# A change to a kernel

A Trainium2 kernel in raw Bass. Each change is traced through the code before it is run; then its result is given, and at the end why.

## The inputs

From the reference program:

~~~python
D_MODEL = 1024
BATCH = 1
SEQ = 128
DEPTH = 1
DEC_BATCH = 1
DEC_SEQ = 1024
PAST_LEN = 128
GRID_W = 64
D_FOURIER = 512
N_FOURIER_GROUPS = 8
FOURIER_GROUP = D_FOURIER // N_FOURIER_GROUPS
D_RWKV = D_MODEL - D_FOURIER
HEAD_SIZE = 64
N_RWKV_HEADS = D_RWKV // HEAD_SIZE
DECAY_LORA = 64
ICLR_LORA = 64
GATE_LORA = 128
D_RWKV_IN = 3 * D_RWKV + 2 * DECAY_LORA + 2 * ICLR_LORA + GATE_LORA
D_IN = D_FOURIER + D_RWKV_IN
D_FF = 2816
N_MOD = 9
RMS_EPS = 1e-6
GN_EPS = 64e-5
kernel_name = 'hybrid_fnet_rwkv7_diffusion_step'
_drawn_inputs = setup_inputs
def setup_inputs(seed: int = 0) -> dict:
    key = jax.random.key(seed)
    ks = jax.random.split(key, 32)
    f32 = jnp.float32
    def nrm(k, shape, s):
        return jax.random.normal(k, shape, f32) * s
    def unif(k, shape, lo, hi):
        return jax.random.uniform(k, shape, f32, lo, hi)
    L = DEPTH
    st_shape = (DEC_BATCH, DEPTH, N_RWKV_HEADS, HEAD_SIZE, HEAD_SIZE)
    return {
        'x_prompt': nrm(ks[0], (BATCH, SEQ, D_MODEL), 1.0),
        'x_sample': nrm(ks[1], (DEC_BATCH, DEC_SEQ, D_MODEL), 1.0),
        'state_fwd': nrm(ks[2], st_shape, 0.5),
        'state_bwd': nrm(ks[3], st_shape, 0.5),
        'c': nrm(ks[4], (DEC_BATCH, D_MODEL), 1.0),
        'c_ctx': nrm(ks[5], (D_MODEL,), 1.0),
        'w_mod': nrm(ks[6], (L, D_MODEL, N_MOD * D_MODEL), 0.5 * D_MODEL ** -0.5),
        'b_mod': nrm(ks[7], (L, N_MOD * D_MODEL), 0.02),
        'norm_g': 1.0 + nrm(ks[8], (L, 3, D_MODEL), 0.05),
        'ffn_w_gate': nrm(ks[9], (L, 2, D_MODEL, D_FF), D_MODEL ** -0.5),
        'ffn_w_up': nrm(ks[10], (L, 2, D_MODEL, D_FF), D_MODEL ** -0.5),
        'ffn_w_down': nrm(ks[11], (L, 2, D_FF, D_MODEL), D_FF ** -0.5),
        'w_in': nrm(ks[12], (L, D_MODEL, D_IN), D_MODEL ** -0.5),
        'shift_mu': unif(ks[13], (L, D_RWKV_IN), 0.2, 0.8),
        'decay_w0': unif(ks[14], (L, 2, D_RWKV), -6.0, -1.0),
        'decay_w2': nrm(ks[15], (L, 2, DECAY_LORA, D_RWKV), 0.5 * DECAY_LORA ** -0.5),
        'iclr_a0': nrm(ks[16], (L, 2, D_RWKV), 0.1),
        'iclr_a2': nrm(ks[17], (L, 2, ICLR_LORA, D_RWKV), 0.5 * ICLR_LORA ** -0.5),
        'gate_g2': nrm(ks[18], (L, GATE_LORA, D_RWKV), GATE_LORA ** -0.5),
        'k_k': 0.85 + nrm(ks[19], (L, D_RWKV), 0.05),
        'k_a': 1.0 + nrm(ks[20], (L, D_RWKV), 0.05),
        'r_k': nrm(ks[21], (L, D_RWKV), 0.1),
        'ln_x_w': 1.0 + nrm(ks[22], (L, D_RWKV), 0.05),
        'ln_x_b': nrm(ks[23], (L, D_RWKV), 0.02),
        'w_out': nrm(ks[24], (L, D_MODEL, D_MODEL), D_MODEL ** -0.5),
        'final_norm': 1.0 + nrm(ks[25], (D_MODEL,), 0.05),
    }
def setup_inputs(seed=0):
    import zlib
    import numpy as np
    out = dict(_drawn_inputs(seed))
    spreads = {}
    factors = {'state_fwd': 8.0, 'state_bwd': 8.0, 'ln_x_w': 8.0, 'ln_x_b': 34.479}
    for name, (base, spread) in spreads.items():
        noise = np.random.default_rng([zlib.crc32(name.encode()), seed]).standard_normal(out[name].shape)
        drawn = base * np.exp(spread * noise) if base else spread * noise
        out[name] = jnp.asarray(drawn.astype(out[name].dtype))
    for name, factor in factors.items():
        out[name] = (out[name] * factor).astype(out[name].dtype)
    return out
~~~

## The kernel

This version passes the check below. Parts that the changes do not touch are left out, as marked.

~~~python
from contextlib import ExitStack
from itertools import count
import numpy as np
import concourse.bass as bass
from concourse import mybir
ALU = mybir.AluOpType
ACT = mybir.ActivationFunctionType
F32 = mybir.dt.float32
F32R = mybir.dt.float32r
BF16 = mybir.dt.bfloat16
P = 128
D = 1024
# ... lines 13 to 17 left out
NC = 3
CW = T // NC
# ... lines 20 to 26 left out
HS = 64
NCH = T // HS
SCH = TS // HS
BI = 16
NZ = 15
DECAY = float(np.exp(-0.5))
RMS_EPS = 1e-6
GN_EPS = 64e-5
PRM = {}
for _name, _n in (("c", 8), ("c_ctx", 8), ("norm_g", 24), ("final_norm", 8), ("shift_mu", 15), ("w0", 8), ("a0", 8),
                  ("k_k", 4), ("k_a", 4), ("r_k", 4), ("ln_w", 4), ("ln_b", 4)):
    PRM[_name] = sum(n for _, n in PRM.values()), _n
NPRM = sum(n for _, n in PRM.values())
C_ID, C_MASK, C_ONE, C_BLK, C_CLS, C_OFF = 0, 128, 384, 512, 640, 644
# ... lines 41 to 63 left out
class Steps:
    def __init__(self, sem, names):
        self.sem, self.names, self.n = sem, list(names), 0
        self.count = {name: i + 1 for i, name in enumerate(self.names)}
        assert len(self.count) == len(self.names)
    def did(self, name, ins):
        assert self.names[self.n] == name, (self.names[self.n], name)
        self.n += 1
        ins.then_inc(self.sem, 1)
    def wait(self, eng, name):
        eng.wait_ge(self.sem, self.count[name])
# ... lines 75 to 77 left out
    def sem(self, name):
        s = self.ctx.enter_context(self.nc.semaphore(name))
        self.sems.append(s)
        return s
# ... lines 82 to 98 left out
def keep_clock(pe, sb, out, columns, n=1):
    for _ in range(n):
        pe.matmul(out[:, 0:columns], sb["cst"][:, C_ID:C_ID + P], sb["cst"][:, 0:columns], start=True, stop=True)
# ... lines 102 to 114 left out
        pe_t = Steps(pe_s, ["prm", "bias"] + [f"x{n}" for n in range(2 * NT)])
        dve_t = Steps(dve_s, ["prm", "bias"] + [f"x{n}" for n in range(0, 2 * NT, 2)])
        act_t = Steps(act_s, [f"x{n}" for n in range(1, 2 * NT, 2)])
# ... lines 118 to 163 left out
                dve_t.did("prm", dve.tensor_copy(sb["prm"][:, :], ps[:, 6, 0:NPRM]))
                pe_t.wait(dve, "bias")
                dve_t.did("bias", dve.tensor_copy(sb["bmod"][:, :], ps[:, 7, 0:NMOD * KD]))
# ... lines 167 to 179 left out
        turned, quad_copied, own, done = st.sem("turned"), st.sem("quad_copied"), st.sem("own"), st.sem("done")
# ... lines 181 to 241 left out
                steps = Steps(done, ["bias", "sc", "g", "h0", "h2"])
                steps.did("bias", dve.tensor_tensor(mod[:, :, :], mod[:, :, :],
                                                    sb["bmod"][:, :].unsqueeze(2).to_broadcast([P, NMOD * KD, 2]), ALU.add))
# ... lines 245 to 251 left out
                    last = dve.tensor_tensor(m, m, sb["prm"][:, at + i * KD:at + (i + 1) * KD].unsqueeze(2)
                                             .to_broadcast([P, KD, 2]), ALU.mult)
# ... lines 254 to 258 left out
        self.sb, self.i, self.h_hi, self.h_lo, self.inv, self.ps, self.stats, self.banks = \
            sb, i, h_hi, h_lo, inv, ps, stats, banks
        self.sq, self.nrm, self.acc = tmp
        self.final = h_lo is None
        self.pe_t = Steps(st.sem("norm_pe"), [f"{n}{c}" for c in range(NC) for n in ("sum", "wide")])
        self.act_t = Steps(st.sem("norm_act"), [
            *self.names("sq", 0, 0, KD), *self.names("sq", 1, 0, KD // 2), "sqrt0", *self.names("sq", 1, KD // 2, KD),
            *self.hi(0, 0, 3), "sqrt1", *self.hi(0, 3, KD),
            *[x for k in range(4) for x in (*self.names("sq", 2, 2 * k, 2 * k + 2), *self.hi(1, k, k + 1))],
            *self.hi(1, 4, 6), "sqrt2", *self.hi(1, 6, KD), *self.hi(2, 0, KD)])
        self.dve_t = Steps(st.sem("norm_dve"), [
            *self.names("acc", 0, 1, KD), *self.names("acc", 1, 1, KD // 2), "ms0", *self.names("acc", 1, KD // 2, KD),
            "inv0", "wide0", *self.chunk(0, 0, 2), "ms1", *self.chunk(0, 2, 4), "inv1", *self.chunk(0, 4, 5), "wide1",
            *self.chunk(0, 5, KD + 1),
            *[x for k in range(4) for x in (*self.names("acc", 2, max(1, 2 * k), 2 * k + 2), *self.chunk(1, k, k + 1))],
            *self.chunk(1, 4, 6), "ms2", *self.chunk(1, 6, 7), "inv2", *self.chunk(1, 7, 8), "wide2",
            *self.chunk(1, 8, KD + 1), *self.chunk(2, 0, KD + 1)])
    @staticmethod
    def names(name, c, first, last):
        return [f"{name}{c}_{k}" for k in range(first, last)]
# ... lines 279 to 322 left out
        inv = self.inv[:, c * NC:(c + 1) * NC]
# ... lines 324 to 354 left out
        cols = slice(c * NC, (c + 1) * NC)
# ... lines 356 to 358 left out
        inv = self.inv[:, c * NC:(c + 1) * NC]
# ... lines 360 to 365 left out
    def dve_head(self, dve):
        self.dve_sums(dve, 0, 1, KD)
        self.dve_sums(dve, 1, 1, KD // 2)
        self.dve_mean(dve, 0)
        self.dve_sums(dve, 1, KD // 2, KD)
        self.dve_inverse(dve, 0)
        self.dve_widen(dve, 0)
# ... lines 373 to 380 left out
        rstd, x = self.ps[:, self.banks[c], 0:CW], self.sb["x"]
# ... lines 382 to 410 left out
    G0, U0, G1, U1, D0, D1 = range(UNITS)
# ... lines 412 to 490 left out
                def split(g, u):
                    act.wait_ge(raw_in[u % RAW], (g * 2 + (u // RAW + 1)) * 16)
                    act.activation(w_hi[:, u, :], raw[:, u % RAW, :], ACT.Copy).then_inc(w_hi_s, 1)
# ... lines 494 to 529 left out
                def split(g, u):
                    dve.wait_ge(w_hi_s, g * UNITS + (u + 1))
                    dve.tensor_tensor(w_lo[:, u, :], raw[:, u % RAW, :], w_hi[:, u, :].bitcast(F32), ALU.subtract)\
                       .then_inc(w_lo_s, 1)
# ... lines 534 to 682 left out
                mt = Steps(mu_s, ["m0", "m1", "m2", "m3", "one", "up", "down"])
# ... lines 684 to 744 left out
        pe_t = Steps(st.sem("pe_s"), ["p0", "p1", "h"] + TOK + ["prompt", "mid"] + [f"{n}{j}" for j in range(NP) for n in "SC"])
        dve_t = Steps(st.sem("dve_s"), ["zero", "first", "e", "o"] + [n for n in TOK if n[0] == "e"] + ["mid"] +
                      [f"{n}{j}" for j in range(NP) for n in ("plus", "minus")])
        act_t = Steps(st.sem("act_s"), ["p0", "p1", "h"] + [n for n in TOK if n[0] == "o"] + ["prompt"] +
                      [f"S{j}" for j in range(NP)])
# ... lines 750 to 855 left out
        act_t = Steps(st.sem("act_s"), ["w0", "w1"] + [f"m{k}" for k in range(KD)] + [f"w{o}" for o in range(2, KD)])
        dve_t = Steps(st.sem("dve_s"), ["w0", "w1"] + [f"m{k}" for k in range(KD)] +
                      [n for o in range(KD) for n in [f"x{o}_{c}" for c in range(NC)] + [f"w{o + 2}"] * (o + 2 < KD)])
        pe_t = Steps(st.sem("pe_s"), [f"o{o}_{c}" for o in range(KD) for c in range(NC)])
# ... lines 860 to 939 left out
        self.reset = sbuf("reset", [P, T], BF16)
        self.w2, self.a2, self.g2 = sbuf("w2", [P, P]), sbuf("a2", [P, P]), sbuf("g2", [P, P])
        self.pp = sbuf("pp", [P, 10])
        self.pn = sbuf("pn", [P, 10])
        self.kk = sbuf("kk", [P, T])
        self.sq = sbuf("sq", [P, T])
        self.bonus = sbuf("bonus", [P, T])
        self.inv = sbuf("inv", [P, 2 * NT])
        self.rkv = sbuf("rkv", [P, 3, T])
        self.ar = sbuf("ar", [P, 2, 2, T])
        self.bk = sbuf("bk", [P, 2, NCH, 2, HS])
        self.gr = sbuf("gr", [P, 2, 2, NCH, 2 * HS])
        self.bt = sbuf("bt", [P, 2, NCH, P])
        self.sv = sbuf("sv", [P, 2, 2, NCH, HS])
        wt = sbuf("wt", [P, 2, 2, NCH, HS])
        self.work = sbuf("work", [P, 6144])
        self.pc = sbuf("pc", [P, 2, NCH])
        self.m = sbuf("m", [P, 2, 2, HS])
        self.mp = sbuf("mp", [P, 2, HS])
        self.m0 = sbuf("m0", [P, 2, HS])
        self.st = sbuf("st", [P, 2, HS])
# ... lines 961 to 964 left out
        self.sw, self.ai = [[w[:, n * T:(n + 1) * T] for n in (m, m + 1)] for m in (0, 2)]
        self.e1, self.e2 = [[g[:, n * T:(n + 1) * T] for n in (m, m + 1)] for m in (4, 6)]
def by_chunk(t):
    return t.rearrange("p (c n) -> p c n", c=NCH)
def reverse(t, d):
    return t[:, ::-1] if d else t
def head_sums(pe, sb, ps, x, tiles=range(NT)):
    for t in tiles:
        last = pe.matmul(ps[:, 2 * t:2 * t + 2], x[:, t * P:(t + 1) * P], sb["cst"][:, C_BLK:C_BLK + P:HS],
                         start=True, stop=True)
    return last
def spread(pe, sb, ps, wide, c):
    for t in range(NC):
        last = pe.matmul(ps[:, t * P:(t + 1) * P], wide[:, (c * NC + t) * P:(c * NC + t + 1) * P],
                         sb["cst"][:, C_ID:C_ID + P], start=True, stop=True)
    return last
# ... lines 981 to 992 stand in the diff
        self.io, self.sb, self.rw, self.zd, self.p, self.ps = io, sb, rw, zd, p, ps
# ... lines 994 to 1007 stand in the diff
        return self.rw.pn[:, PP[name]:PP[name] + 1]
    def sync(self, sp):
        rw, cols = self.rw, bass.ds(self.p * P, P)
        for n in (1, 0, 2):
            sp.dma_start(rw.rkv[:, n, :], self.zd[bass.ds(self.p + NP * n, 1), :, :].rearrange("a p t -> p (a t)"))\
              .then_inc(self.z_in[n], 16)
        for dst, name, sem in ((rw.w2, "decay_w2", self.w_in[0]), (rw.a2, "iclr_a2", self.w_in[1])):
            sp.dma_start(dst[:, :], self.io[name][0].rearrange("d i n -> (d i) n")[:, cols]).then_inc(sem, 16)
    def pe(self, pe, i):
        rw = self.rw
# ... lines 1018 to 1039 left out
    def act(self, act, i):
        rw, t = self.rw, self.act_t
        if i == 0:
            act.wait_ge(self.z_in[1], 16)
            self.dve_t.wait(act, "ka1")
            t.did("kraw", act.activation(rw.kk[:, :], rw.rkv[:, 1, :], ACT.Identity, scale=self.par("k_k")))
            t.wait(act, "kraw")
            t.did("sq", act.activation(rw.sq[:, :], rw.kk[:, :], ACT.Square))
        for name in self.act_names(i):
            if name == "sqrt":
# ... lines 1050 to 1109 stand in the diff
        lora_in, lora_s, ones = st.sem("lora_in"), st.sem("lora_s"), st.sem("ones")
        zeros, zeros_out = st.sem("zeros"), st.sem("zeros_out")
        prep = Prep(st, io, sb, rw, zd, 0, ps)
        with st.block() as block:
# ... lines 1114 to 1139 left out
            def _(dve):
                dve.memset(rw.reset[:, :], 1.0).then_inc(ones, 1)
# ... lines 1142 to 1149 stand in the diff
    inv = rw.mp[:, 0, 0:2 * NT]
    par = lambda n: rw.pp[:, PP[n]:PP[n] + 1]
    with Stage(nc) as st, nc.psum_tensor(fresh("p_ps"), [P, 8, 512], F32) as ps:
        lo, hi = ps[:, 0:3, 0:CW], ps[:, 3:6, 0:CW]
        pe_t = Steps(st.sem("pe_s"), ["mean", "gate", "var", "rstd"])
        dve_t = Steps(st.sem("dve_s"), ["y", "centre", "var", "inv", "wide", "norm", "bonus", "gate"])
        act_t = Steps(st.sem("act_s"), ["sq", "sqrt", "affine"])
# ... lines 1157 to 1200 left out
                dve_t.did("bonus", dve.tensor_tensor(y, y, rw.bonus[:, :], ALU.add))
                pe_t.wait(dve, "gate")
                dve_t.wait(dve, "bonus")
                dve_t.did("gate", dve.tensor_tensor(b3(y), hi, b3(y), ALU.mult))
# ... lines 1205 to 1208 left out
def rw_pair(nc, io, sb, rw, zd, md, nd, ud, utd, p, done, more):
    GC, NU = 3, 6
    NG, NB, LANES = NCH // GC, NCH // NU, 2 * 2 * NCH
    G1 = 2 * NG
    rows_of = [slice(HS * h, HS * h + HS) for h in range(2)]
    work, ident = rw.work, sb["cst"][:, C_ID:C_ID + P]
    rkv = rw.rkv[:, :, :].rearrange("p n t -> p (n t)")
# ... lines 1216 to 1223 left out
    at = rw.bk[:, :, :, 0, :]
    y, yb, rows = rw.y[:, :], work[:, 2 * T:3 * T], rw.kk[:, :]
    cols = lambda t, c: t[:, c * CW:(c + 1) * CW]
    norm_inv = rw.mp[:, 0, 0:2 * NT]
    par = lambda n: rw.pp[:, PP[n]:PP[n] + 1]
    order = [list(range(SCH, NCH)) + list(range(SCH)), list(range(NCH - 1, SCH - 1, -1)) + list(range(SCH - 1, -1, -1))]
    NPC = NCH - SCH
    SD = [(i, d) for i in range(NCH) for d in range(2)]
# ... lines 1232 to 1238 stand in the diff
    jobs += many("u", 0, 0, 2 * NB) + many("f", 1, 0, NB) + many("z", 1, 0, NB) + many("y", 0, 0, NB) + post("gate", NC)
    jobs += many("b", 1, 0, NG) + many("w", 1, 0, NB) + many("a", 1, 0, NB) + many("q", 1, 0, NB) + many("rkk", 0, 0, NC)
    jobs += many("x", 1, 0, NB) + many("u", 1, 0, 2 * NB) + many("y", 1, 0, NB)
    name = lambda k, d, n: f"{k}{d}_{n}"
    on_act = lambda k, d, n: k in ("n", "v", "s", "b", "a", "z", "f", "q", "y") or k == "u" and n % 2 == 0
# ... lines 1244 to 1261 stand in the diff
    act_names += act_of("u", 0) + act_of("f", 1) + act_of("z", 1) + names("affine", 0, 0, NC * done) + act_of("y", 0)
    act_names += act_of("b", 1) + act_of("a", 1) + act_of("q", 1) + act_of("u", 1) + act_of("y", 1)
    with Stage(nc) as st, nc.psum_tensor(fresh("g_ps"), [P, 8, 512], F32) as ps:
        pe_t = Steps(st.sem("pe_s"), [name(*job) for job in jobs])
        dve_t = Steps(st.sem("dve_s"), dve_names)
        act_t = Steps(st.sem("act_s"), act_names)
        pool_t = Steps(st.sem("pool_s"), ["zero", "one"])
        n_out, n_in, u_out, u_in, t_out, t_in = ([st.sem(f"{n}{d}") for d in range(2)]
# ... lines 1270 to 1280 stand in the diff
            if on_act(k, d, n):
# ... lines 1282 to 1284 left out
        with st.block() as block:
            @block.sync
            def _(sp):
# ... lines 1288 to 1318 left out
                if done:
                    pe_t.wait(sp, name("gate", 0, NC - 1))
                sp.dma_start(rw.g2[:, :], io["gate_g2"][0][:, bass.ds(p * P, P)]).then_inc(g_in, 16)
                if done:
                    dve_t.wait(sp, name("gate", 0, NC - 1))
                    sp.dma_start(md[bass.ds(p + (NP - 1), 1), :, :].rearrange("a p t -> p (a t)"), y).then_inc(y_out, 16)
                if more:
                    pe_t.wait(sp, name("x", 1, NB - 1))
                    dve_t.wait(sp, name("rkk", 0, NC - 1))
# ... lines 1328 to 1336 stand in the diff
                    sp.wait_ge(u_in[d], 16)
# ... lines 1338 to 1343 left out
            def _(pool):
                both = work[0:LANES, 2 * T + 1024:2 * T + 2048]
# ... lines 1346 to 1361 left out
            def _(pe):
# ... lines 1363 to 1368 left out
                def pair(k, d, q, count, one):
                    for j in range(count):
                        for h in range(2):
                            ins = one(ps[:, bank[k, d, 2 * q + h], :], rows_of[h], h, q * count + j, j)
                            if j == count - 1:
                                pe_t.did(name(k, d, 2 * q + h), ins)
                for n, (k, d, q) in enumerate(jobs):
# ... lines 1376 to 1437 left out
                    elif k == "y":
                        copied(pe, "x", d, q)
# ... lines 1440 to 1449 stand in the diff
                    elif k == "rstd":
                        dve_t.wait(pe, "wide")
# ... lines 1452 to 1455 left out
                for job in jobs[-8:]:
                    copied(pe, *job)
# ... lines 1458 to 1465 stand in the diff
                    spe_t.did(f"S{i}_{d}", last)
                def m_part(i, d):
# ... lines 1468 to 1500 stand in the diff
                six = out.rearrange("p (c n) -> p c n", c=NU)
                cs = slice(q * NU, (q + 1) * NU)
# ... lines 1503 to 1532 left out
            def _(dve):
                did = dve_t.did
                def ends(d):
                    act_t.wait(dve, f"P{d}")
                    did(f"pc{d}", dve.tensor_copy(rw.pc[:, d, :], rw.e1[d][:, 0 if d else HS - 1::HS]))
                def read(d):
                    start = slice(HS - 1, HS) if d else slice(0, 1)
                    here, before = (slice(0, HS - 1), slice(1, HS)) if d else (slice(1, HS), slice(0, HS - 1))
                    a, k = by_chunk(rw.ar[:, d, 0, :]), by_chunk(rw.kk[:, :])
                    did(f"first{d}", dve.tensor_copy(a[:, :, start], k[:, :, start]))
                    did(f"A{d}", dve.tensor_tensor(a[:, :, here], k[:, :, here], by_chunk(rw.e1[d])[:, :, before], ALU.mult))
                def write(d, n):
                    if n == 0:
                        act_t.wait(dve, f"iP{d}")
                    did(f"{'BK'[n]}{d}", dve.tensor_tensor(rw.bk[:, d, :, n, :], rw.bk[:, d, :, n, :], by_chunk(rw.e2[d]), ALU.mult))
                def receive(d):
                    did(f"R{d}", dve.tensor_tensor(rw.ar[:, d, 1, :], rw.rkv[:, 0, :], rw.e1[d], ALU.mult))
                def outside(d):
                    mask = sb["cst"][:, C_OFF + d * HS:C_OFF + (d + 1) * HS].unsqueeze(1).to_broadcast([P, NU, HS])
                    for q in range(NB):
                        act_t.wait(dve, name("n", d, q))
                        did(name("n", d, q), dve.tensor_tensor(
                            noff[d][:, q * NU:(q + 1) * NU, :],
                            ps[:, bank["n", d, q], 0:NU * HS].rearrange("p (c n) -> p c n", c=NU), mask, ALU.mult))
                def masked(d, q):
                    g, h = divmod(q, 2)
                    pe_t.wait(dve, name("g", d, q))
                    mask = sb["cst"][:, C_MASK + d * P:C_MASK + (d + 1) * P].unsqueeze(1).to_broadcast([P, GC, P])
                    did(name("g", d, q), dve.tensor_tensor(
                        rw.gr[:, d, h, g * GC:(g + 1) * GC, :],
                        ps[:, bank["g", d, q], 0:GC * P].rearrange("p (c n) -> p c n", c=GC), mask, ALU.mult))
                def invert(d, a, b):
                    for r in range(a, b):
# ... lines 1566 to 1573 left out
                        rows, cs = (slice(j + 1, BI), slice(0, j + 1)) if d else (slice(0, j), slice(j, BI))
# ... lines 1575 to 1583 left out
                def product(k, d):
                    for q in range(NB):
                        pe_t.wait(dve, name(k, d, q))
                        xs = x[d][:, q * NU:(q + 1) * NU, :]
                        did(name(k, d, q), dve.tensor_tensor(
                            xs, xs, ps[:, bank[k, d, q], 0:NU * HS].rearrange("p (c n) -> p c n", c=NU),
                            ALU.subtract if k == "w" else ALU.add))
# ... lines 1591 to 1617 stand in the diff
                receive(1)
                if done:
                    for c in range(NC):
                        did(name("mean", 0, c), dve.scalar_tensor_tensor(cols(y, c), out_of("mean", c), -1.0 / HS, cols(y, c),
                                                                         ALU.mult, ALU.add))
# ... lines 1623 to 1636 left out
                if done:
                    act_t.wait(dve, "sqrt")
                    did("inv", dve.reciprocal(norm_inv, norm_inv))
                    dve_t.wait(dve, "inv")
# ... lines 1641 to 1646 stand in the diff
                        act_t.wait(dve, name("affine", 0, c))
                        did(name("bonus", 0, c), dve.tensor_tensor(cols(y, c), cols(y, c), cols(rw.bonus, c), ALU.add))
                    for c in range(NC):
# ... lines 1650 to 1655 stand in the diff
                inner(1)
                if done:
                    act_t.wait(dve, name("affine", 0, NC - 1))
                did("pp", dve.tensor_copy(rw.pp[:, :], rw.pn[:, :]))
# ... lines 1660 to 1680 stand in the diff
                    for job in jobs:
                        if job[:2] == (k, d) and on_act(*job):
# ... lines 1683 to 1690 stand in the diff
                drain("s", 0)
# ... lines 1692 to 1695 left out
                if done:
                    for c in range(NC):
                        dve_t.wait(act, name("mean", 0, c))
# ... lines 1699 to 1706 left out
                if done:
                    for c in range(NC):
                        dve_t.wait(act, name("rstd", 0, c))
                        act_t.did(name("affine", 0, c), act.activation(cols(y, c), cols(y, c), ACT.Identity, bias=par("ln_b"),
                                                                       scale=par("ln_w")))
# ... lines 1712 to 1715 left out
                drain("u", 1)
# ... lines 1717 to 1736 stand in the diff
        nd, ud, utd = ([nc.dram_tensor(f"{n}_dram{d}", [P * T + HS], F32).ap() for d in range(2)] for n in ("n", "u", "ut"))
# ... lines 1738 to 1743 left out
def mixer(nc, io, sb, zd, md, xd):
    with nc.sbuf_tensor("mx_u", [P, NP, T], F32) as u:
        with nc.sbuf_tensor("h1_hi", [P, KD, T], F32R) as h_hi, nc.sbuf_tensor("h1_lo", [P, KD, T], F32R) as h_lo:
            project_stage(nc, io, sb, h_hi, h_lo, zd, u)
        fourier_stage(nc, io, sb, u, md, xd)
def out_stage(nc, io, sb, y):
    with Stage(nc) as st, nc.psum_tensor("ou_ps", [P, 8, 512], F32) as ps, nc.sbuf_tensor("ou_y", [P, 4, D], F32) as rows, \
            nc.sbuf_tensor("ou_n", [P, 3, T], F32) as tmp, nc.sbuf_tensor("ou_inv", [P, NT], F32) as inv:
# ... lines 1752 to 1795 left out
def program(nc, io, upto=99):
    with ExitStack() as ctx:
# ... lines 1798 to 1801 left out
        zd = nc.dram_tensor("z_dram", [NZ, P, T], F32).ap()
        md = nc.dram_tensor("mixed_dram", [KD, P, T], F32).ap()
        xd = nc.dram_tensor("x_dram", [KD, P, T], F32).ap()
        with nc.sbuf_tensor("x", [P, KD, T], F32) as x:
# ... lines 1806 to 1808 left out
            with nc.sbuf_tensor("h0_hi", [P, KD, T], F32R) as h_hi, nc.sbuf_tensor("h0_lo", [P, KD, T], F32R) as h_lo:
# ... lines 1810 to 1812 left out
        with nc.sbuf_tensor("x_again", [P, KD, T], F32) as x:
            sb["x"] = x
            output_stage(nc, io, sb, md, xd)
            if upto >= 3:
                with nc.sbuf_tensor("h2_hi", [P, KD, T], F32R) as h_hi, nc.sbuf_tensor("h2_lo", [P, KD, T], F32R) as h_lo:
# ... lines 1818 to 1836 left out
~~~

## The check

Each version is built for the chip and then run in the instruction-level simulator with its race detector on. The run must end, and the outputs must be finite and agree with the reference within bounds. A version can fail by a data race, a semaphore race, a deadlock, NaN or inf, wrong values, a read of memory that it has not written, or a refusal by the build. The simulator fills memory that was never written with NaN and refuses most reads of bytes that still belong to an earlier tile.

## Change 1, to the kernel above

~~~diff
--- before.py
+++ after.py
@@ -981,12 +981,14 @@
 def widen(eng, wide, inv):
     return eng.tensor_copy(wide.rearrange("p (u n) -> p u n", n=HS), inv[:, :].unsqueeze(2).to_broadcast([P, 2 * NT, HS]))
 PP = {n: i for i, n in enumerate(("w0_0", "w0_1", "a0_0", "a0_1", "k_k", "k_a", "r_k", "ln_w", "ln_b", "one_ka"))}
-PREP_PE = {1: ("ss_0", "a0_0"), 2: ("ss_1", "a0_1"), 3: ("ss_2", "a0_2"), 4: ("a1_0", ), 5: ("a1_1", ), 6: ("a1_2", ),
-           7: ("kk_0", ), 8: ("kk_1", ), 9: ("kk_2", ), 10: ("w0_0", ), 11: ("w0_1", ), 12: ("w0_2", ),
-           13: ("w1_0", ), 14: ("w1_1", ), 15: ("w1_2", )}
-PREP_ACT = {4: ("sqrt", ), 5: ("kda0", ), 7: ("kda1", )}
-PREP_DVE = {1: ("ss_0", ), 2: ("ss_1", ), 3: ("ss_2", ), 5: ("inv", "wide"), 6: ("kd0", ), 8: ("kk_0", "kd1"), 9: ("kk_1", ),
-            10: ("kk_2", ), 11: ("ak0", ), 12: ("ak1", ), 13: ("kds", ), 14: ("rkk", ), 15: ("scan0", ), 16: ("scan1", )}
+PREP_PE = {0: ("a0_0", ), 1: ("a0_1", ), 2: ("ss_0", "ss_1"), 3: ("ss_2", ), 4: ("a0_2", ), 5: ("w0_0", ), 6: ("w0_1", ),
+           7: ("kk_0", ), 8: ("kk_1", ), 9: ("kk_2", ), 10: ("w0_2", ), 11: ("a1_0", ), 12: ("a1_1", ), 13: ("a1_2", ),
+           14: ("w1_0", ), 15: ("w1_1", ), 16: ("w1_2", )}
+PREP_ACT = {2: ("kda0_0", ), 3: ("kda0_1", ), 4: ("sqrt", ), 6: ("kda0_2", ), 13: ("kda1_0", ), 14: ("kda1_1", ), 15: ("kda1_2", )}
+PREP_DVE = {3: (("ss_0", "ss_1"), ("kd0_0", )), 4: (("ss_2", ), ("kd0_1", )), 5: ((), ("inv", )), 6: (("wide", ), ()),
+            7: (("kd0_2", ), ("scan0_0", )), 8: (("kk_0", ), ("scan0_1", )), 9: (("kk_1", ), ()), 10: (("kk_2", ), ("ak0_0", )),
+            11: (("ak0_1", ), ("scan0_2", )), 12: (("ak0_2", ), ()), 13: (("ak1_0", ), ()), 14: (("kd1_0", ), ("ak1_1", )),
+            15: (("kd1_1", ), ("ak1_2", )), 16: (("kd1_2", ), ("scan1_0", )), 17: (("scan1_1", ), ("scan1_2", ))}
 class Prep:
     ITEMS = [name for i in sorted(PREP_PE) for name in PREP_PE[i]]
     def __init__(self, st, io, sb, rw, zd, p, ps):
@@ -994,14 +996,14 @@
         self.z_in, self.w_in = [st.sem(f"z_in{n}") for n in range(3)], [st.sem(f"w_in{n}") for n in range(2)]
         self.pe_t = Steps(st.sem("prep_pe"), self.ITEMS)
         self.act_t = Steps(st.sem("prep_act"), ["kraw", "sq"] + [x for i in range(NCH) for x in self.act_names(i)])
-        self.dve_t = Steps(st.sem("prep_dve"), ["pn", "ka1"] + [x for i in range(NCH) for x in self.dve_names(i)])
+        self.dve_t = Steps(st.sem("prep_dve"), ["pn", "ka1"] + [x for i in range(NCH) for slot in range(2) for x in self.dve_names(i, slot)])
     def items(self, i):
         return list(PREP_PE.get(i, ()))
     def act_names(self, i):
         out = [x for x in self.items(i) if x[0] in "wa"]
         return out + list(PREP_ACT.get(i, ()))
-    def dve_names(self, i):
-        return list(PREP_DVE.get(i, ()))
+    def dve_names(self, i, slot):
+        return list(PREP_DVE.get(i, ((), ()))[slot])
     def of(self, name):
         return (self.act_t if name[0] in "wa" else self.dve_t)
     def par(self, name):
@@ -1050,60 +1052,54 @@
                 self.dve_t.wait(act, "ss_2")
                 t.did(name, act.activation(rw.inv[:, :], rw.inv[:, :], ACT.Sqrt))
             elif name.startswith("kda"):
-                d = int(name[-1])
-                t.wait(act, f"a{d}_{NC - 1}")
-                t.did(name, act.activation(rw.bk[:, d, :, 1, :], by_chunk(rw.ai[d]), ACT.Identity, bias=self.par("one_ka"),
-                                           scale=self.par("k_a")))
+                d, c = int(name[3]), int(name[-1])
+                cs = slice(c * NCH // NC, (c + 1) * NCH // NC)
+                t.wait(act, f"a{d}_{c}")
+                t.did(name, act.activation(rw.bk[:, d, cs, 1, :], by_chunk(rw.ai[d])[:, cs], ACT.Identity,
+                                           bias=self.par("one_ka"), scale=self.par("k_a")))
             else:
                 d, c = int(name[1]), int(name[-1])
                 self.pe_t.wait(act, name)
                 dst = (rw.sw if name[0] == "w" else rw.ai)[d]
                 t.did(name, act.activation(dst[:, c * CW:(c + 1) * CW], self.ps[:, self.ITEMS.index(name) % 2, 0:CW],
                                            ACT.Sigmoid, bias=self.par(f"{name[0]}0_{d}")))
-    def dve(self, dve, i):
+    def dve_head(self, dve):
+        at, t = PRM["w0"][0], self.dve_t
+        t.did("pn", dve.tensor_copy(
+            self.rw.pn[:, 0:9].unsqueeze(2),
+            self.sb["prm"][:, at:at + 36].rearrange("p (n f) -> p n f", f=4)[:, :, bass.ds(self.p, 1)]))
+        t.wait(dve, "pn")
+        t.did("ka1", dve.tensor_scalar(self.par("one_ka"), self.par("k_a"), -1.0, 1.0, ALU.mult, ALU.add))
+    def dve(self, dve, i, slot):
         rw, t = self.rw, self.dve_t
-        if i == 0:
-            at = PRM["w0"][0]
-            t.did("pn", dve.tensor_copy(
-                rw.pn[:, 0:9].unsqueeze(2),
-                self.sb["prm"][:, at:at + 36].rearrange("p (n f) -> p n f", f=4)[:, :, bass.ds(self.p, 1)]))
-            t.wait(dve, "pn")
-            t.did("ka1", dve.tensor_scalar(self.par("one_ka"), self.par("k_a"), -1.0, 1.0, ALU.mult, ALU.add))
-        for name in self.dve_names(i):
-            d = int(name[-1]) if name[-1].isdigit() else None
-            if name.startswith("ss"):
+        for name in self.dve_names(i, slot):
+            kind, c = name.split("_") if "_" in name else (name, "0")
+            c, d = int(c), int(kind[-1]) if kind[-1].isdigit() else None
+            cols, cs = slice(c * CW, (c + 1) * CW), slice(c * NCH // NC, (c + 1) * NCH // NC)
+            if kind == "ss":
                 self.pe_t.wait(dve, name)
-                cols = slice(d * 2 * NC, (d + 1) * 2 * NC)
-                ins = dve.tensor_scalar(rw.inv[:, cols], self.ps[:, self.ITEMS.index(name) % 2, cols], 1e-24, None, ALU.max)
-            elif name == "inv":
+                six = slice(c * 2 * NC, (c + 1) * 2 * NC)
+                ins = dve.tensor_scalar(rw.inv[:, six], self.ps[:, self.ITEMS.index(name) % 2, six], 1e-24, None, ALU.max)
+            elif kind == "inv":
                 self.act_t.wait(dve, "sqrt")
                 ins = dve.reciprocal(rw.inv[:, :], rw.inv[:, :])
-            elif name == "wide":
+            elif kind == "wide":
                 t.wait(dve, "inv")
                 ins = widen(dve, rw.sq[:, :], rw.inv)
-            elif name.startswith("kk_"):
+            elif kind == "kk":
                 self.pe_t.wait(dve, name)
-                cols = slice(d * CW, (d + 1) * CW)
                 ins = dve.tensor_tensor(rw.kk[:, cols], self.ps[:, self.ITEMS.index(name) % 2, 0:CW], rw.kk[:, cols], ALU.mult)
-            elif name.startswith("kd") and d is not None:
-                self.act_t.wait(dve, f"kda{d}")
-                ins = dve.tensor_tensor(rw.bk[:, d, :, 1, :], rw.bk[:, d, :, 1, :], by_chunk(rw.rkv[:, 1, :]), ALU.mult)
-            elif name.startswith("ak"):
-                t.wait(dve, f"kk_{NC - 1}")
-                self.act_t.wait(dve, f"a{d}_{NC - 1}")
-                ins = dve.tensor_tensor(rw.bk[:, d, :, 0, :], by_chunk(rw.ai[d]), by_chunk(rw.kk[:, :]), ALU.mult)
-            elif name.startswith("scan"):
-                t.wait(dve, f"ak{d}")
-                self.act_t.wait(dve, f"w{d}_{NC - 1}")
-                ins = dve.tensor_tensor_scan(reverse(rw.ai[d], d), rw.reset[:, :], reverse(rw.sw[d], d), 0.0, ALU.mult, ALU.add)
-            elif name == "kds":
-                t.wait(dve, "kd1")
-                dve.wait_ge(self.z_in[0], 16)
-                self.pe_t.wait(dve, f"kk_{NC - 1}")
-                ins = dve.tensor_tensor(by_chunk(rw.sq[:, :]), rw.bk[:, 0, :, 1, :], rw.bk[:, 1, :, 1, :], ALU.add)
+            elif kind[:2] == "kd":
+                self.act_t.wait(dve, f"kda{d}_{c}")
+                ins = dve.tensor_tensor(rw.bk[:, d, cs, 1, :], rw.bk[:, d, cs, 1, :], by_chunk(rw.rkv[:, 1, :])[:, cs], ALU.mult)
+            elif kind[:2] == "ak":
+                t.wait(dve, f"kk_{c}")
+                self.act_t.wait(dve, f"a{d}_{c}")
+                ins = dve.tensor_tensor(rw.bk[:, d, cs, 0, :], by_chunk(rw.ai[d])[:, cs], by_chunk(rw.kk[:, :])[:, cs], ALU.mult)
             else:
-                t.wait(dve, "kds")
-                ins = dve.scalar_tensor_tensor(rw.sq[:, :], rw.sq[:, :], self.par("r_k"), rw.rkv[:, 0, :], ALU.mult, ALU.mult)
+                self.act_t.wait(dve, f"w{d}_{c}")
+                ins = dve.tensor_tensor_scan(reverse(rw.sw[d][:, cols], d), rw.reset[:, 0:CW], reverse(rw.sw[d][:, cols], d), 0.0,
+                                             ALU.mult, ALU.add)
             t.did(name, ins)
 def rw_first(nc, io, sb, rw, zd, cleared):
     with Stage(nc) as st, nc.psum_tensor(fresh("f_ps"), [P, 2, 512], F32) as ps:
@@ -1142,8 +1138,10 @@
                 dve.wait_ge(ones, 1)
                 dve.memset(rw.reset[:, ::HS], 0.0).then_inc(ones, 1)
                 dve.wait_ge(ones, 2)
+                prep.dve_head(dve)
                 for i in range(NCH):
-                    prep.dve(dve, i)
+                    for slot in range(2):
+                        prep.dve(dve, i, slot)
 def rw_last(nc, sb, rw, md, p):
     y, yb, wide, c2 = rw.y[:, :], rw.work[:, 2 * T:3 * T], rw.work[:, 0:T], rw.work[:, T:2 * T]
     b3 = lambda t: t.rearrange("p (c n) -> p c n", c=NC)
@@ -1232,7 +1230,7 @@
     old = lambda i, d: rw.m0[:, d, :] if i == NPC else rw.m[:, i % 2, d, :]
     many = lambda k, d, a, b: [(k, d, q) for q in range(a, b)]
     post = lambda k, n: many(k, 0, 0, n) if done else []
-    jobs = many("n", 0, 0, NB) + many("g", 0, 0, 8) + many("n", 1, 0, NB) + many("g", 0, 8, G1) + many("v", 0, 0, NG)
+    jobs = many("n", 0, 0, NB) + many("n", 1, 0, NB) + many("g", 0, 0, G1) + many("v", 0, 0, NG)
     jobs += [("s", 0, 0)] + many("b", 0, 0, NG) + many("a", 0, 0, NB) + many("z", 0, 0, NB) + post("mean", NC)
     jobs += many("f", 0, 0, NB) + many("g", 1, 0, 2) + many("w", 0, 0, NB) + many("g", 1, 2, 6) + many("q", 0, 0, NB)
     jobs += post("var", 1) + many("g", 1, 6, 10) + many("x", 0, 0, NB) + many("g", 1, 10, G1) + post("rstd", NC)
@@ -1244,18 +1242,18 @@
     on_dve = lambda k, d, n: k in ("n", "g", "w", "x", "mean", "var", "rstd", "gate", "rkk") or k == "u" and n % 2 == 1
     names = lambda k, d, a, b: [name(*job) for job in many(k, d, a, b)]
     inv_of = lambda d, a, b: [f"{k}{d}_{r}" for r in range(a, b) for k in ("times", "minus")]
-    share = [(BI - 1) * n // 8 for n in range(9)]
+    share = [(BI - 1) * n // 4 for n in range(5)]
     act_of = lambda k, d: [name(*job) for job in jobs if job[:2] == (k, d) and on_act(*job)]
     odd = lambda d: [name("u", d, n) for n in range(1, 2 * NB, 2)]
-    dve_names = ["y"] * done + ["pc0", "first0", "A0", "B0", "K0", "R0"] + names("n", 0, 0, NB) + ["pc1", "first1", "A1", "B1"]
-    dve_names += names("g", 0, 0, 4)
-    for n in range(8):
-        dve_names += inv_of(0, share[n], share[n + 1]) + [name("g", 0, 4 + n)]
-    dve_names += ["t0"] + names("n", 1, 0, NB) + inv_of(1, 0, BI - 1) + ["t1", "K1", "R1"]
+    dve_names = ["y"] * done + ["pc0", "first0", "A0", "B0", "pc1", "first1", "A1", "B1", "K0", "R0"]
+    dve_names += names("n", 0, 0, NB) + names("n", 1, 0, NB) + names("g", 0, 0, 8)
+    for n in range(4):
+        dve_names += inv_of(0, share[n], share[n + 1]) + [name("g", 0, 8 + n)]
+    dve_names += ["t0"] + inv_of(1, 0, BI - 1) + ["t1", "K1", "R1"]
     dve_names += names("mean", 0, 0, NC * done) + names("g", 1, 0, 2) + names("w", 0, 0, NB) + names("g", 1, 2, 6)
     dve_names += names("var", 0, 0, done) + names("g", 1, 6, 10) + names("x", 0, 0, NB) + names("g", 1, 10, G1)
-    dve_names += ["inv", "wide"] * done + names("rstd", 0, 0, NC * done) + odd(0) + names("bonus", 0, 0, NC * done)
-    dve_names += names("gate", 0, 0, NC * done) + names("w", 1, 0, NB) + names("rkk", 0, 0, NC) + names("x", 1, 0, NB) + odd(1)
+    dve_names += ["inv", "wide"] * done + names("rstd", 0, 0, NC * done) + ["rk0"] + odd(0) + names("bonus", 0, 0, NC * done)
+    dve_names += names("gate", 0, 0, NC * done) + names("w", 1, 0, NB) + ["rk1"] + names("rkk", 0, 0, NC) + names("x", 1, 0, NB) + odd(1)
     dve_names += ["pp"]
     act_names = ["P0", "iP0", "P1", "iP1"] + act_of("n", 0) + act_of("n", 1) + act_of("v", 0) + act_of("s", 0) + act_of("b", 0)
     act_names += act_of("a", 0) + act_of("z", 0) + act_of("f", 0) + names("sq", 0, 0, NC * done) + act_of("q", 0) + ["sqrt"] * done
@@ -1270,11 +1268,11 @@
                                                  for n in ("n_out", "n_in", "u_out", "u_in", "t_out", "t_in"))
         y_out, s_in, g_in, out_s = st.sem("y_out"), st.sem("s_in"), st.sem("g_in"), st.sem("out_s")
         bank = {job: n % 8 for n, job in enumerate(jobs)}
-        spe_t = Steps(st.sem("spe_s"), [x for i in range(NCH) for x in (f"S{i}_0", f"S{i}_1", f"M{i}_0", f"M{i}_1", f"Y{i}_0", f"Y{i}_1")]
-                      + ["st0", "st1"])
+        spe_t = Steps(st.sem("spe_s"), [x for i in range(NCH) for x in (f"S{i}_0", f"S{i}_1", *[f"Y{i - 1}"] * (i > 0), f"M{i}",
+                                                                  *["st"] * (i == NPC + 1))] + [f"Y{NCH - 1}"])
         sdve_t = Steps(st.sem("sdve_s"), ["zero"] + [x for i in range(NCH) for x in
                                                      [f"S{i}_0", f"S{i}_1"] + [f"M{i}_0", f"M{i}_1"]])
-        sact_t = Steps(st.sem("sact_s"), [f"Y{i}_{d}" for i, d in SD] + ["st0", "st1"])
+        sact_t = Steps(st.sem("sact_s"), [x for i in range(NCH) for x in [f"Y{i}"] + ["st"] * (i == NPC)])
         spool_t = Steps(st.sem("spool_s"), [f"mp{i}_{d}" for i, d in SD])
         prep = Prep(st, io, sb, rw, zd, p + 1, ps[:, 6:8, :]) if more else None
         def copied(eng, k, d, n):
@@ -1328,9 +1326,9 @@
                     prep.sync(sp)
                     for sem in prep.z_in + prep.w_in:
                         sp.wait_ge(sem, 16)
+                sact_t.wait(sp, "st")
                 for d, key in enumerate(("state_f", "state_b")):
-                    sact_t.wait(sp, f"st{d}")
-                    sp.dma_start(io[key][0, 0, bass.ds(p * 2, 2), :, :].rearrange("h v k -> (h v) k"), rw.mp[:, d, :])\
+                    sp.dma_start(io[key][0, 0, bass.ds(p * 2, 2), :, :].rearrange("h v k -> (h v) k"), rw.m0[:, d, :])\
                       .then_inc(out_s, 16)
                 for d in range(2):
                     sp.wait_ge(t_in[d], 16)
@@ -1440,10 +1438,10 @@
                         copied(pe, "a", d, q)
                         last = heads(out, q, lambda rows, h, c: at[rows, d, c, :], lambda rows, h, c: x[d][rows, c, :])
                     elif k in ("mean", "rkk"):
-                        if k == "mean":
-                            dve_t.wait(pe, "y")
-                        last = pe.matmul(out[:, 0:CW], sb["cst"][:, C_BLK:C_BLK + P], cols(y if k == "mean" else rw.sq, q),
-                                         start=True, stop=True)
+                        dve_t.wait(pe, "y" if k == "mean" else "rk1")
+                        for x_ in (y, ) if k == "mean" else (rw.sq, rw.kk):
+                            last = pe.matmul(out[:, 0:CW], sb["cst"][:, C_BLK:C_BLK + P], cols(x_, q),
+                                             start=x_ is not rw.kk, stop=x_ is not rw.sq)
                     elif k == "var":
                         act_t.wait(pe, name("sq", 0, NC - 1))
                         last = head_sums(pe, sb, out, rows)
@@ -1458,8 +1456,6 @@
                 def s_part(i, d):
                     c = order[d][i]
                     sdve_t.wait(pe, f"M{i - 1}_{d}" if i else "zero")
-                    if i:
-                        sact_t.wait(pe, f"Y{i - 1}_{d}")
                     for h in range(2):
                         last = pe.matmul(ps[0:HS, 2 * d + h, 0:HS], rw.ar[rows_of[h], d, 0, c * HS:(c + 1) * HS],
                                          old(i, d)[rows_of[h]], start=True, stop=True)
@@ -1468,33 +1464,45 @@
                     c = order[d][i]
                     sdve_t.wait(pe, f"S{i}_{d}")
                     for h in range(2):
-                        last = pe.matmul(ps[rows_of[h], 4 + d, 0:HS], rw.bt[:, d, c, HS * h:HS * h + HS],
+                        last = pe.matmul(ps[rows_of[h], 4, d * HS:(d + 1) * HS], rw.bt[:, d, c, HS * h:HS * h + HS],
                                          rw.sv[:, d, h, c, :], start=True, stop=True)
-                    spe_t.did(f"M{i}_{d}", last)
-                def y_part(i, d):
-                    c = order[d][i]
-                    for h in range(2):
-                        pe.matmul(ps[rows_of[h], 2 * d + h, HS:2 * HS], rw.sv[:, d, h, c, :], rw.gr[:, d, h, c, HS:2 * HS],
-                                  start=True, stop=False)
-                    for h in range(2):
-                        last = pe.matmul(ps[rows_of[h], 2 * d + h, HS:2 * HS], old(i, d)[rows_of[h]],
-                                         rw.ar[rows_of[h], d, 1, c * HS:(c + 1) * HS], start=False, stop=True)
-                    spe_t.did(f"Y{i}_{d}", last)
+                    if d:
+                        spe_t.did(f"M{i}", last)
+                def y_part(i):
+                    if i:
+                        sact_t.wait(pe, f"Y{i - 1}")
+                    out = lambda d, h: ps[rows_of[h], 5, d * HS:(d + 1) * HS]
+                    for d in range(2):
+                        c = order[d][i]
+                        for h in range(2):
+                            pe.matmul(out(d, h), old(i, d)[rows_of[h]], rw.ar[rows_of[h], d, 1, c * HS:(c + 1) * HS],
+                                      start=d == 0, stop=False)
+                    for d in range(2):
+                        c = order[d][i]
+                        for h in range(2):
+                            last = pe.matmul(out(d, h), rw.sv[:, d, h, c, :], rw.gr[:, d, h, c, HS:2 * HS], start=False, stop=d == 1)
+                    spe_t.did(f"Y{i}", last)
                 for i in range(NCH):
                     for d in range(2):
                         s_part(i, d)
-                    keep_clock(pe, sb, ps[:, 4, P:3 * P], 2 * P, 2 if i < 4 else 1)
-                    for part in (m_part, y_part):
-                        for d in range(2):
-                            part(i, d)
-                    if more:
+                    if i:
+                        y_part(i - 1)
+                    else:
+                        keep_clock(pe, sb, ps[:, 4, P:3 * P], 2 * P, 2)
+                    for d in range(2):
+                        m_part(i, d)
+                    if i == NPC + 1:
+                        sact_t.wait(pe, f"Y{NPC}")
+                        for h in range(2):
+                            for d in range(2):
+                                last = pe.matmul(ps[rows_of[h], 5, 2 * P + d * HS:2 * P + (d + 1) * HS], rw.st[rows_of[h], d, :],
+                                                 ident[rows_of[h], rows_of[h]], start=True, stop=True)
+                        spe_t.did("st", last)
+                    if more and prep.items(i):
                         prep.pe(pe, i)
-                for d in range(2):
-                    sact_t.wait(pe, f"Y{NCH - 1}_{d}")
-                    for h in range(2):
-                        last = pe.matmul(ps[rows_of[h], 2 * d + h, HS:2 * HS], rw.st[rows_of[h], d, :],
-                                         ident[rows_of[h], rows_of[h]], start=True, stop=True)
-                    spe_t.did(f"st{d}", last)
+                    else:
+                        keep_clock(pe, sb, ps[:, 6 + i % 2, :], 2 * P)
+                y_part(NCH - 1)
             def finish(eng, tr, k, d, q, copy, neg):
                 pe_t.wait(eng, name(k, d, q))
                 out = ps[:, bank[k, d, q], 0:GC * P]
@@ -1591,27 +1599,32 @@
                 def out_of(k, c):
                     pe_t.wait(dve, name(k, 0, c))
                     return ps[:, bank[k, 0, c], 0:CW]
+                def both(d):
+                    if d == 1 and done:
+                        pe_t.wait(dve, name("rstd", 0, NC - 1))
+                    dve_t.wait(dve, f"R{d}")
+                    did(f"rk{d}", dve.scalar_tensor_tensor(by_chunk((rw.sq, rw.kk)[d][:, :]), by_chunk(rw.ar[:, d, 1, :]),
+                                                           rw.pn[:, PP["r_k"]:PP["r_k"] + 1], rw.bk[:, d, :, 1, :],
+                                                           ALU.mult, ALU.mult))
                 def inner(d):
                     for q in range(1, 2 * NB, 2):
                         finish(dve, dve_t, "u", d, q, dve.tensor_copy, lambda o, i: dve.tensor_scalar(o, i, -1.0, None, ALU.mult))
                 if done:
                     did("y", dve.tensor_tensor(y, y, yb, ALU.add))
-                ends(0)
-                read(0)
-                write(0, 0)
+                for d in range(2):
+                    ends(d)
+                    read(d)
+                    write(d, 0)
                 write(0, 1)
                 receive(0)
-                outside(0)
-                ends(1)
-                read(1)
-                write(1, 0)
+                for d in range(2):
+                    outside(d)
+                for n in range(8):
+                    masked(0, n)
                 for n in range(4):
-                    masked(0, n)
-                for n in range(8):
                     invert(0, share[n], share[n + 1])
-                    masked(0, 4 + n)
+                    masked(0, 8 + n)
                 turn(0)
-                outside(1)
                 invert(1, 0, BI - 1)
                 turn(1)
                 write(1, 1)
@@ -1641,6 +1654,7 @@
                     did("wide", widen(dve, rows, norm_inv))
                     for c in range(NC):
                         did(name("rstd", 0, c), dve.tensor_tensor(cols(y, c), out_of("rstd", c), cols(y, c), ALU.mult))
+                both(0)
                 inner(0)
                 if done:
                     for c in range(NC):
@@ -1650,6 +1664,7 @@
                         dve_t.wait(dve, name("bonus", 0, c))
                         did(name("gate", 0, c), dve.tensor_tensor(cols(y, c), out_of("gate", c), cols(y, c), ALU.mult))
                 product("w", 1)
+                both(1)
                 for c in range(NC):
                     did(name("rkk", 0, c), dve.tensor_tensor(cols(rw.bonus, c), out_of("rkk", c), cols(rw.rkv[:, 2, :], c), ALU.mult))
                 product("x", 1)
@@ -1660,21 +1675,24 @@
                 sdve_t.did("zero", dve.memset(rw.m[:, 0, :, :], 0.0))
                 if more:
                     dve_t.wait(dve, "pp")
+                    prep.dve_head(dve)
                 for i in range(NCH):
                     for d in range(2):
                         c = order[d][i]
                         spe_t.wait(dve, f"S{i}_{d}")
                         sdve_t.did(f"S{i}_{d}", dve.tensor_tensor(rw.sv[0:HS, d, :, c, :], ps[0:HS, 2 * d:2 * d + 2, 0:HS],
                                                                   rw.gr[0:HS, d, :, c, 0:HS], ALU.add))
+                    if more:
+                        prep.dve(dve, i, 0)
                     for d in range(2):
                         c = order[d][i]
                         new = rw.st[:, d, :] if i == NPC - 1 else rw.m[:, (i + 1) % 2, d, :]
-                        spe_t.wait(dve, f"M{i}_{d}")
+                        spe_t.wait(dve, f"M{i}")
                         spool_t.wait(dve, f"mp{i}_{d}")
-                        sdve_t.did(f"M{i}_{d}", dve.scalar_tensor_tensor(new, ps[:, 4 + d, 0:HS], rw.pc[:, d, c:c + 1],
+                        sdve_t.did(f"M{i}_{d}", dve.scalar_tensor_tensor(new, ps[:, 4, d * HS:(d + 1) * HS], rw.pc[:, d, c:c + 1],
                                                                         rw.mp[:, d, :], ALU.mult, ALU.add))
                     if more:
-                        prep.dve(dve, i)
+                        prep.dve(dve, i, 1)
             @block.scalar
             def _(act):
                 def drain(k, d):
@@ -1683,8 +1701,8 @@
                             finish(act, act_t, *job, lambda o, i: act.activation(o, i, ACT.Copy),
                                    lambda o, i: act.activation(o, i, ACT.Copy, scale=-1.0))
                 for d in range(2):
-                    act_t.did(f"P{d}", act.activation(rw.e1[d], rw.ai[d], ACT.Exp, scale=-DECAY))
-                    act_t.did(f"iP{d}", act.activation(rw.e2[d], rw.ai[d], ACT.Exp, scale=DECAY))
+                    act_t.did(f"P{d}", act.activation(rw.e1[d], rw.sw[d], ACT.Exp, scale=-DECAY))
+                    act_t.did(f"iP{d}", act.activation(rw.e2[d], rw.sw[d], ACT.Exp, scale=DECAY))
                 drain("n", 0)
                 drain("n", 1)
                 drain("v", 0)
@@ -1717,20 +1735,21 @@
                 drain("y", 1)
                 if done:
                     act.wait_ge(y_out, 16)
-                for i, d in SD:
-                    c = order[d][i]
-                    spe_t.wait(act, f"Y{i}_{d}")
-                    for h in range(2):
-                        last = act.activation((y, yb)[d][rows_of[h], c * HS:(c + 1) * HS], ps[rows_of[h], 2 * d + h, HS:2 * HS], ACT.Copy)
-                    sact_t.did(f"Y{i}_{d}", last)
-                    if more and d:
-                        prep.act(act, i)
-                for d in range(2):
-                    spe_t.wait(act, f"st{d}")
-                    sdve_t.wait(act, f"M{NCH - 1}_{d}")
-                    for h in range(2):
-                        last = act.activation(rw.mp[rows_of[h], d, :], ps[rows_of[h], 2 * d + h, HS:2 * HS], ACT.Copy)
-                    sact_t.did(f"st{d}", last)
+                if more:
+                    prep.act(act, 0)
+                for i in range(NCH):
+                    spe_t.wait(act, f"Y{i}")
+                    for d in range(2):
+                        c = order[d][i]
+                        last = act.activation((y, yb)[d][:, c * HS:(c + 1) * HS], ps[:, 5, d * HS:(d + 1) * HS], ACT.Copy)
+                    sact_t.did(f"Y{i}", last)
+                    if i == NPC:
+                        spe_t.wait(act, "st")
+                        for d in range(2):
+                            last = act.activation(rw.m0[:, d, :], ps[:, 5, 2 * P + d * HS:2 * P + (d + 1) * HS], ACT.Copy)
+                        sact_t.did("st", last)
+                    if more and i + 1 < NCH:
+                        prep.act(act, i + 1)
 def rwkv(nc, io, sb, zd, md):
     with ExitStack() as ctx:
         rw = Rwkv(nc, ctx)
~~~

### Trace

1. The diff, in order.
   - The `PREP_*` tables are re-timed. `PREP_PE` now covers trips 0 to 16. `PREP_DVE` has two slots per trip.
   - `Prep`: `kda`, `kd`, `ak` and `scan` run per third. The scan is done in place in `rw.sw`. `kds` and the prep's `rkk` are gone, and `dve_head` is split off.
   - `rw_first` calls the head and both slots.
   - The `rw_pair` job order, `share` and the name lists change, with new `rk0` and `rk1`.
   - `spe_t` and `sact_t` are relabelled. Y{i} covers both directions, and one `st` falls mid-loop.
   - The state output leaves from `rw.m0`.
   - The PE `rkk` job becomes a two-matmul sum.
   - The PE state loop puts M in bank 4, Y in bank 5 and `st` in bank 5 columns 256 to 383. `keep_clock` writes bank `6 + i % 2`.
   - The DVE `both` is new, and the masks and the inversion are reordered. M is read from bank 4.
   - ACT: `P`/`iP` read `rw.sw`. Y and `st` are copied from bank 5, and `prep.act` runs one trip ahead.

2. Constants. The sequences give T = 128 + 1024 = 1152. With CW = T // 3 = 384 and HS = 64, NCH = 18, SCH = 16 and NPC = 2. A third is 6 chunks, so `slice(c * NCH // NC, ...)` gives 0:6, 6:12 and 12:18. These match columns 0:384, 384:768 and 768:1152.

3. Can a scan by thirds lose a carry? `rw.reset[:, ::HS] = 0`, so every 64 columns the state resets, and 384 is a multiple of 64. With d = 1 data and output are reversed within the third, and `reset[:, 0:CW]` still places zeros every 64. Initial 0.0 suits each third. The in-place scan reads and writes the same view element by element, and ACT's `P`/`iP` read the result from `rw.sw`. This closes.

4. Does `rkk` still sum both directions? `both(0)` writes `rw.sq` and `both(1)` writes `rw.kk` as R·r_k·K. PE waits for `rk1`, which counts after `rk0`. The matmuls use start=True then False for `rw.sq`, `rw.kk`, and stop on the second. R{d} carries e1 and K{d} carries e2, the exponentials of opposite sign, so the product equals r·k_d. For a done pair `rows` is `rw.kk`, and `both(1)` waits for PE `rstd` 2, the last reader of the widened values. The sum is sound.

5. Step names in the state loop. PE performs S_0, S_1, Y{i-1} for i > 0, M, then `st` at i = 3. The list has `["st"] * (i == NPC + 1)` in the same place and `Y17` last. `sact_t` has Y0, Y1, Y2, st, Y3 and so on, and ACT performs that. No assertion trips.

6. Accumulation in bank 5. The first two matmuls, d = 0 with h = 0 and h = 1, have start=True and lie in quadrants 0-1 and 2-3. The d = 1 matmuls have start=False on columns 64:128, whose bits were just cleared, so they overwrite. The four `sv` matmuls add. The Trainium skill's PSUM page gives this idiom: only the first matmul in a bank and quadrant starts, with disjoint columns. Closed.

7. Could the loop lock? At i = 3 PE waits for sact Y2. ACT needs only spe Y2, which was issued just before. ACT then waits for `st`, which PE issues next. Item `ss_2` (index 4) should need the bank of `ss_0`, released by DVE (3, slot 0) after S3, which PE has issued. `kk_0` at trip 7 needs `wide` from DVE (6, 0). `sqrt` in `prep.act(4)` needs `ss_2` from DVE (4, 0) after S4. No cycle shows. The bank-release lines in `Prep.pe` are left out.

8. Is bank 5 free when Y3 is written? PE reaches `y_part(3)` at i = 4. Its wait is `sact_t.wait(pe, f"Y{i - 1}")`, that is Y2, value 3. The `st` copies count as value 4. ACT reads bank 5 columns 256:384 for them after spe `st`. PE's only other waits before Y3 are sdve M3, which needs spe M3 and spool, and M3 was issued before `st`. DVE (3, 0) takes `ss_0`, `ss_1`, and DVE (3, 1) takes `kd0_0`, needing `kda0_0` from `prep.act(2)`, which ran before Y2. None of these implies that the `st` copy is done. So PE's writes to bank 5, columns 0:128, are unordered with ACT's reads of bank 5 in the same quadrants. The skill's PSUM page names this a collision even at disjoint columns. The bytes differ, so this is a bank conflict rather than an overlap.

9. `keep_clock(pe, sb, ps[:, 6 + i % 2, :], 2 * P)` runs where `prep.items(i)` is empty. With `more`, that is i = 17 only, giving bank 7, columns 0:256. What is in bank 7 then? ITEMS indices: a0_0 0, a0_1 1, ss_0 2, ss_1 3, ss_2 4, a0_2 5, w0_0 6, w0_1 7, kk_0..2 8 to 10, w0_2 11, a1_0..2 12 to 14, w1_0 15, w1_1 16, w1_2 17. Odd index 17 is `self.ps[:, 1]` of `ps[:, 6:8, :]`, so bank 7 columns 0:384 hold `w1_2`.

10. Does PE wait for ACT to read `w1_2` first? ACT's order is copy Y15, `prep.act(16)` = w1_2 sigmoid, copy Y16. PE at i = 17 waits for sdve M16, for sact Y15 in `y_part(16)`, and for sdve S17 in `m_part`. Y15 is counted before the sigmoid. DVE before S17 has done (16, 0), `kd1_2`, needing `kda1_2` from `prep.act(15)`, and (16, 1), `scan1_0`, needing `w1_0`. `scan1_2`, the DVE wait on `w1_2`, is in (17, 1), after M17. No chain reaches the sigmoid. PE therefore overwrites columns 0:256 that ACT may still be reading: same bytes, no order. The other `w`/`a` items are followed by items rather than by `keep_clock`.

11. Other `keep_clock` uses. At i = 0 bank 4 columns 128:384 come before `m_part(0)`, with PE writes only. Without `more`, banks 6 and 7 have no reader after the `jobs[-8:]` waits. M in bank 4 is read by DVE after `M{i}` and rewritten only after S{i+1}, which follows both M updates on DVE. These close.

12. `rw.m0` reuse. ACT writes it after `st`, which is after S2 and Y2 on PE and after M2, hence mp2 on Pool. The SP store waits for sact `st`. Closed.

13. Weighing. No build refusal or lock is visible. Two accesses lack an order on every trace of the waits: PE `keep_clock` on bank 7 against ACT's `w1_2` read, the stronger because the bytes coincide, and Y3's bank 5 write against the `st` copy. The race detector is expected to report an unordered PSUM access before any value comparison is reached.

Verdict before the run: it fails with a data race (chance of passing: 10 in 100).

### Result

The version failed with a data race.

~~~text
PsumBankConflict: PSUM bank conflict (core 0): PE WRITE(g_ps1) and the earlier Activation READ(g_ps1) both use PSUM bank 5, partitions 0-31, and nothing orders them: the earlier instruction is Activation instruction #548 and engine PE is only synchronized with Activation instructions through #546.
Prior Instruction I-6731 : ACT Activation out=[dt.float32@rw_m0_set+64:[[128, 128], [1, 64]]] in=[dt.float32@g_ps1_set+2880:[[4096, 128], [1, 64]], 0, 1, 0] func=ActivationFunctionType.Copy  update:S[sact_s]++1
Current Instruction I-5722 :  PE Matmult wait:S[sact_s]>=3 out=[dt.float32@g_ps1_set+2560:[[4096, 64], [1, 64]]] in=[dt.float32@rw_ar_set+1216:[[4608, 64], [1, 64]], dt.float32@rw_m_set+128:[[256, 64], [1, 64]]] start_tensor_calc=True stop_tensor_calc=False tile_size=(64, 64) tile_position=(0, 0) 
~~~

## Trying a fix

Step 8 found it: Activation #548 is the second `st` copy, PE's Y3 matmul waits only for `sact_s` 3 (Y2, through #546), and `st` counts 4. `y_part(3)` must wait for `st`. Step 10's unordered `w1_2` read also needs mending: bank 6 instead of 7.

~~~diff
--- before.py
+++ after.py
@@ -1471,5 +1471,5 @@
                 def y_part(i):
                     if i:
-                        sact_t.wait(pe, f"Y{i - 1}")
+                        sact_t.wait(pe, "st" if i == NPC + 1 else f"Y{i - 1}")
                     out = lambda d, h: ps[rows_of[h], 5, d * HS:(d + 1) * HS]
                     for d in range(2):
@@ -1502,5 +1502,5 @@
                         prep.pe(pe, i)
                     else:
-                        keep_clock(pe, sb, ps[:, 6 + i % 2, :], 2 * P)
+                        keep_clock(pe, sb, ps[:, 6, :], 2 * P)
                 y_part(NCH - 1)
             def finish(eng, tr, k, d, q, copy, neg):
~~~

Count 4 covers both `st` copies, and PE issues `st` in trip 3, before it waits in trip 4, so no cycle arises. In trip 17 bank 6 last held `w1_1`, whose sigmoid precedes the Y15 copy that PE has already waited for. Without `more`, bank 6 has no reader in the loop. The remaining risk is a fault in pairs the run has not reached, or in the left-out lines of `Prep.pe`. Chance of passing: 83 in 100.

The patched version passed the check.

The run confirms that the two edits together pass the check; it does not prove the bank 6 edit alone, and the patched version was not run on a chip. The wait for `st` cures the reported fault with one needed order: Y3's matmuls no longer overlap the `st` copies. Moving `keep_clock` gives up only its alternation between banks 6 and 7 without `more`. No other place to mend shows in the printed code.

## Why change 1 failed

The rule is bank and quadrant, not columns: the message names bank and partitions, and the Trainium skill's PSUM page says the same. Before the change the state matmuls stood after the loop, and PE waited for each direction's last Y copy first.

A chip would be harmed if the two overlap in time: the page reports an error and mostly wrong data for the colliding reader, here the state output. Whether they overlap there is not run.

The trace in hindsight. Step 8 decided it. One slip there: "PE's only other waits before Y3 are sdve M3" omits `sdve_t.wait(pe, f"S{i}_{d}")` in `m_part(3)` and whatever the left-out `Prep.pe` lines wait for; S3 implies no `st` copy, so the finding stands.

Steps 9 and 10 recount correctly, and no printed wait orders the `w1_2` sigmoid before `keep_clock` at i = 17. No run named that pair, so it is likely a second fault; the patched version writes bank 6 there and does not have it. Step 13 called it "the stronger", yet bank 5 was reported. Step 7 rests on left-out release lines.

To carry over. When a new result is placed in a PSUM bank that a loop rewrites, check that the next write to that bank is ordered after another engine's last read of every part of it in the quadrants written, not just of the part with the same columns. Do the same for filler matmuls that take over a bank with a pending reader.
